# A change to a kernel

A Trainium2 kernel in raw Bass for eight cores. Each change is traced through the code before it is run; then its result is given, and at the end why.

## The inputs

From the reference program:

~~~python
D_MODEL = 2048
BATCH = 1
SEQ = 8192
DEPTH = 1
DEC_BATCH = 32
DEC_SEQ = 4
PAST_LEN = 16384
D_MIX = D_MODEL
D_ATTN = D_MIX // 2
D_CHUNK = D_MIX - D_ATTN
HEAD_DIM = 64
N_HEADS_A = D_ATTN // HEAD_DIM
CHUNK = 128
GROUP_WIDTH_B = 128
N_GROUPS_B = D_CHUNK // GROUP_WIDTH_B
DILATIONS = ((128, 1), (512, 4), (2048, 16))
MAX_WINDOW = 2048
BLOCK = 128
ROPE_THETA = 10000.0
EPS = 1e-6
NEG_INF = -1e30
SPLITS = (D_ATTN, 2 * D_ATTN, 3 * D_ATTN, 4 * D_ATTN, 4 * D_ATTN + D_CHUNK, 4 * D_ATTN + 2 * D_CHUNK)
D_IN = 4 * D_ATTN + 3 * D_CHUNK
def setup_inputs(seed: int = 0) -> dict:
    key = jax.random.key(seed)
    ks = jax.random.split(key, 14)
    wb = min(MAX_WINDOW, PAST_LEN)
    nrm = jax.random.normal
    f32 = jnp.float32
    return {
        'x_prompt': nrm(ks[0], (BATCH, SEQ, D_MODEL), f32),
        'x_sample': nrm(ks[1], (DEC_BATCH, DEC_SEQ, D_MODEL), f32),
        'cache_k': nrm(ks[2], (DEPTH, DEC_BATCH, wb, N_HEADS_A, HEAD_DIM), f32),
        'cache_v': nrm(ks[3], (DEPTH, DEC_BATCH, wb, N_HEADS_A, HEAD_DIM), f32),
        'norm_g': 1.0 + 0.02 * nrm(ks[4], (DEPTH, D_MODEL), f32),
        'w_in': nrm(ks[5], (DEPTH, D_MODEL, D_IN), f32) * D_MODEL ** -0.5,
        'ln_g': 1.0 + 0.02 * nrm(ks[6], (DEPTH, D_CHUNK), f32),
        'ln_b': 0.02 * nrm(ks[7], (DEPTH, D_CHUNK), f32),
        'w_s': nrm(ks[8], (DEPTH, N_GROUPS_B, CHUNK, CHUNK), f32) * CHUNK ** -0.5,
        'b_s': 1.0 + 0.02 * nrm(ks[9], (DEPTH, N_GROUPS_B, CHUNK), f32),
        'w_out': nrm(ks[10], (DEPTH, D_MIX, D_MODEL), f32) * D_MIX ** -0.5,
        'final_g': 1.0 + 0.02 * nrm(ks[11], (D_MODEL,), f32),
    }
~~~

## The kernel

This version passes the check below. Parts that the changes do not touch are left out, as marked.

~~~python
import numpy as np
from contextlib import ExitStack
import concourse.bass as bass
import concourse.mybir as mybir
from concourse.bass_utils import run_bass_kernel_spmd
F32, BF16 = mybir.dt.float32, mybir.dt.bfloat16
AF = mybir.ActivationFunctionType
ALU = mybir.AluOpType
AX = mybir.AxisListType
NCORES = 8
D = 2048
DIN = 7168
TOWN = 1024
THALO = 2048
EPS = 1e-6
SCALE = 0.125
C_Q, C_K, C_V, C_GA, C_U, C_VC, C_GB = 0, 1024, 2048, 3072, 4096, 5120, 6144
def sl(start, n, step):
    return slice(start, start + (n - 1) * step + 1, step)
class Arena:
    def __init__(self, ap, nwords):
        self.ap = ap
        self.n = nwords
        self.p = 0
    def f32(self, n):
        self.p = (self.p + 15) // 16 * 16
        a = self.ap[:, self.p:self.p + n]
        self.p += n
        assert self.p <= self.n, ("arena overflow", self.p, self.n)
        return a
    def bf(self, n):
        assert n % 2 == 0
        return self.f32(n // 2).bitcast(BF16)
def blk_rows(n):
    if n < 24:
        return 128, (n % 8) * 128
    return 16, 1024
PIECES = [C_K, C_K + 512, C_V, C_V + 512, C_VC, C_VC + 512, C_U, C_U + 512, C_Q, C_Q + 512]
SLOT = [1, 2, 0, 3, 1, 2, 0, 1, 2, 0]
SLOT_USE = [SLOT[:p].count(SLOT[p]) for p in range(10)]
PREV_PIECE = [max([q for q in range(p) if SLOT[q] == SLOT[p]], default=None) for p in range(10)]
CBLK = [24] + list(range(16, 24))
TSPLIT = ((0, 352), (352, 344), (696, 344))
def tile_list():
    def nat(n, p):
        return (p, n, blk_rows(n)[1], blk_rows(n)[0])
    out = [nat(n, p) for p in range(4) for n in range(8)]
    out += [nat(n, p) for n in range(8, 20) for p in range(4)]
    out += [nat(n, p) for p in range(4) for n in range(20, 25)]
    out += [nat(n, p) for n in CBLK for p in (4, 5)]
    out += [(p, cb, t0, nt) for p in (6, 7) for cb in range(4) for (t0, nt) in TSPLIT]
    out += [nat(n, p) for p in (8, 9) for n in range(16, 25)]
    return out
TILES = tile_list()
NT = len(TILES)
LAST_OF_P = [max(k for k, t in enumerate(TILES) if t[0] == p) for p in range(10)]
FIRST_OF_P = [min(k for k, t in enumerate(TILES) if t[0] == p) for p in range(10)]
ROPES = [k for k, t in enumerate(TILES) if t[0] in (0, 1, 8, 9)]
ROPE_OF = {k: r for r, k in enumerate(ROPES)}
NKR = sum(1 for k in ROPES if TILES[k][0] < 2)
KVT = [k for k, t in enumerate(TILES) if t[0] < 4]
VSCR = [k for k in KVT if TILES[k][0] >= 2 and TILES[k][1] < 24]
VSCR_OF = {k: i for i, k in enumerate(VSCR)}
OWN = [k for k in KVT if TILES[k][1] >= 16]
OWN_OF = {k: i for i, k in enumerate(OWN)}
OWNK = [k for k in OWN if TILES[k][0] < 2]
OWNV = [k for k in OWN if TILES[k][0] >= 2]
LAST_READ = {n: max(k for k in KVT if TILES[k][1] == n) for n in range(25)}
LAST_ROPE_OF_BLK = {n: max(ROPE_OF[k] for k in KVT if TILES[k][1] == n and TILES[k][0] < 2) for n in range(25)}
MULS = [k for k, t in enumerate(TILES) if t[0] in (6, 7)]
MUL_OF = {k: q for q, k in enumerate(MULS)}
FIRST_MID = next(k for k, t in enumerate(TILES) if t[1] == 8)
GCOLS = [('b', 0), ('b', 1)]
# ... lines 74 to 76 left out
GTILES = [(kind, c, t0, nt) for (kind, c) in GCOLS for (t0, nt) in TSPLIT]
NG = len(GTILES)
GPIECES = [(kind, 2 * q) for q in range(4) for kind in ('b', 'a')]
GPIECE_LAST = [max(g for g, t in enumerate(GTILES) if t[0] == kind and t[1] in (c, c + 1)) for (kind, c) in GPIECES]
def order_p():
    ev = [('W', 0), ('W', 1)]
    st = dict(x=0, s=0, t=0, fr=0)
    def build(n):
        while st['x'] <= min(n + 2, 24):
            ev.append(('X', st['x']))
            st['x'] += 1
            if st['x'] <= 2:
                ev.append(('S', st['s']))
                st['s'] += 1
        while st['s'] <= min(n + 1, 24):
            ev.append(('S', st['s']))
            st['s'] += 1
        ev.append(('T', n))
        st['t'] = n + 1
    roped = []
    muls = []
    for k, (p, b, t0, nt) in enumerate(TILES):
# ... lines 99 to 144 left out
        if k >= FIRST_OF_P[6] + 4 and muls:
            ev.append(('D', muls.pop(0)))
            if len(muls) > 1:
                ev.append(('D', muls.pop(0)))
        if k == FIRST_OF_P[7]:
            ev.append(('TQ', 0))
    while roped:
        ev.append(('F', ROPE_OF[roped.pop(0)]))
    return ev
ORDERP = order_p()
def order_a():
    ss = [(0, 0), (1, 0)]
    for it in range(32):
        ss += [(it, 1), (it, 2), (it, 3), (it, 4)]
        if it % 2 == 1 and it + 3 < 32:
            ss.append((it // 2 + 2, 0))
    chunks = [(g, j) for g in range(NG - 3) for j in range(16)]
    ev, pos, gpos, late, made = [], 2, 0, [], 0
    for u in range(160):
        h, i = u // 20, u % 20
        if h >= 1 and i == 0:
            ev.append(('QZ', h))
        ev.append(('QK', u))
        if made < len(late) and late[made][0] <= u:
            ev.append(('GY', late[made][1]))
            made += 1
        n = len(chunks) * (u + 1) // 160
        while gpos < n:
            g, j = chunks[gpos]
            m = min(n - gpos, 16 - j)
            ev.append(('G', g, j, j + m))
            gpos += m
            if j + m == 16:
                ev.append(('GE', g))
                late.append((u + 1, g))
        if u >= 2:
            ev.append(('PV', u - 2))
        if h >= 1 and i == 1:
            ev.append(('XC', h - 1))
        if h >= 1 and i == 2:
            ev.append(('FIN', h - 1))
        if late and made and not (h >= 1 and i in (1, 2)):
            ev.append(('GM', late.pop(0)[1]))
            made -= 1
        if h >= 1 and i == 4:
            ev.append(('WO', h - 1))
        if u >= 1 and u % 10 != 9 and pos < len(ss):
            ev.append(('SS',) + ss[pos])
            pos += 1
            if pos == len(ss):
                ev.append(('WO', 8))
        if gpos >= 16 * (GPIECE_LAST[5] + 1) and ('WO', 9) not in ev:
            ev.append(('WO', 9))
    ev += [('PV', 158), ('PV', 159), ('XC', 7)]
    ev += [('GY', g) for _, g in late[made:]]
    ev += [('GM', g) for _, g in late]
    for g in range(NG - 3, NG):
        ev += [('G', g, 0, 16), ('GE', g), ('GY', g)]
        if g == NG - 3:
            ev.append(('FIN', 7))
    ev += [('GM', g) for g in range(NG - 3, NG)]
    assert pos == len(ss), (pos, len(ss))
    order = [e[0] + str(e[1]) for e in ev if e[0] in ('GE', 'GY', 'GM')]
    assert all(order.index('GY%d' % g) < order.index('GE%d' % (g + 1)) for g in range(NG - 1))
    return ev
ORDERA = order_a()
def build_program():
    nc = bass.Bass("TRN2", target_bir_lowering=False)
    def din(name, shape, dt=F32):
        return nc.dram_tensor(name, list(shape), dt, kind="ExternalInput").ap()
    def dout(name, shape, dt=F32):
        return nc.dram_tensor(name, list(shape), dt, kind="ExternalOutput").ap()
# ... lines 217 to 242 left out
    kscr = nc.dram_tensor("kscr", [4, 1024, 1024], BF16, kind="Internal").ap()
    cvscr = nc.dram_tensor("cvscr", [4, 1024, 1024], BF16, kind="Internal").ap()
    woscr = nc.dram_tensor("woscr", [D, D], BF16, kind="Internal").ap()
    vscr = nc.dram_tensor("vscr", [3072, 8 * 192], BF16, kind="Internal").ap()
    w_in_v = w_in.rearrange("(j p) c -> p j c", p=128)
    w_out_v = woscr.rearrange("(j p) c -> p j c", p=128)
    NW = 53200
    with ExitStack() as es:
        arena_t = es.enter_context(nc.sbuf_tensor("arena", [128, NW], F32))
        ps = es.enter_context(nc.psum_tensor("ps", [128, 4096], F32))
        psb = ps[:, :].bitcast(BF16)
        def sem(name):
            return es.enter_context(nc.semaphore(name))
        def sems(name, n):
            return [sem("%s%d" % (name, i)) for i in range(n)]
        A = Arena(arena_t, NW)
        ident = A.bf(128)
# ... lines 260 to 263 left out
        KT = A.bf(8 * 3072).rearrange("p (h t) -> p h t", h=8)
# ... lines 265 to 267 left out
        QTA = A.bf(8 * 1040).rearrange("p (h t) -> p h t", h=8)
        CT = A.bf(8 * 1040).rearrange("p (h t) -> p h t", h=8)
# ... lines 270 to 280 left out
        A.p = aq_mark
# ... lines 282 to 286 left out
        A.p = aq_mark
# ... lines 288 to 291 left out
        A.p = s3_mark
# ... lines 293 to 301 left out
        A.p = s3_mark
# ... lines 303 to 308 left out
        A.p = wm_mark
        mtab = A.bf(5 * 512).rearrange("p (m f) -> p m f", m=5)
        masks = A.bf(288).rearrange("p (b m q) -> p b m q", b=4, m=9)
        QsBD = A.bf(4 * 8 * 8).rearrange("p (b h q) -> p b h q", b=4, h=8)
# ... lines 313 to 318 left out
        A.p = ln_mark
        Vt = A.bf(37 * 192).rearrange("p (m c) -> p m c", m=37)
        KTsP = A.bf(8 * 128).rearrange("p (h t) -> p h t", h=8)
        A.p = s3_mark
        PTf = [A.bf(512) for _ in range(3)]
        QZ = A.bf(2 * 1024).rearrange("p (e t) -> p e t", e=2)
        KTc = [A.bf(8 * 128).rearrange("p (m c) -> p m c", m=8) for _ in range(2)]
        rD = A.f32(1024)
        gx = A.f32(352)
        gc = A.f32(352)
        gy = [A.bf(352) for _ in range(3)]
        assert A.p <= wm_mark
        wg_marks = [r_mark + 4096, r_mark + 6144, r_mark + 8192]
        WG = []
        for a in wg_marks:
            A.p = a
            WG.append(A.bf(16 * 256).rearrange("p (j c) -> p j c", j=16))
        Kc, Vc, WoK = [], [], []
        for a in (r_mark + 10240, r_mark + 2048):
            A.p = a
            Kc.append(A.bf(8 * 256).rearrange("p (m c) -> p m c", m=8))
            Vc.append(A.bf(8 * 256).rearrange("p (m c) -> p m c", m=8))
            A.p = a
            WoK += [A.bf(2048), A.bf(2048)]
        A.p = wg_marks[2]
        WoG = [A.bf(2048), A.bf(2048)]
        A.p = r_mark
        XYc = [A.f32(1024) for _ in range(2)]
        A.p = xnT_mark
# ... lines 348 to 350 left out
        A.p = ln_mark
        fgb = A.f32(2048)
        def wo_rows(j):
            if 8 <= j < 15:
                return [KT[:, j - 8, 0:1024], KT[:, j - 8, 1024:2048]]
            if j == 15 or j < 2:
                a = {15: 0, 0: 2, 1: 4}[j]
                return [KT[:, a, 2048:3072], KT[:, a + 1, 2048:3072]]
            r = WoK[j - 2] if j < 6 else WoG[j - 6]
            return [r[:, 0:1024], r[:, 1024:2048]]
        XY = ps[:, 0:2048].rearrange("p (e t) -> p e t", e=2)
        pkt = psb[:, 7 * 1024:7 * 1024 + 512].rearrange("p (m c) -> p m c", m=4)
        pSs = [ps[:, 7 * 512 + 256 + 96 * i:7 * 512 + 256 + 96 * i + 72].rearrange("p (m q) -> p m q", m=9) for i in range(2)]
        pNs = [ps[:, 7 * 512 + 256 + 96 * i + 72:7 * 512 + 256 + 96 * i + 80] for i in range(2)]
        pDs = [ps[:, 7 * 512 + 256 + 96 * i + 80:7 * 512 + 256 + 96 * i + 88] for i in range(2)]
        s_const = sem("const_in")
        s_gbc = sem("gbc_in")
        s_xin = sems("x_in", 2)
# ... lines 369 to 378 left out
        s_nat = sem("nat_full")
# ... lines 380 to 400 left out
        s_vcn = sem("vc_norm_done")
# ... lines 402 to 410 left out
        s_qs = sem("qsbd_done")
        s_vin = sems("v_in", 3)
# ... lines 413 to 426 left out
        s_pt = sem("pt_done")
        s_pv = sem("pv_done")
        s_ln = sem("ln_done")
        s_rd = sem("rd_done")
        s_fm = sem("fin_mul_done")
        s_kc = sems("kc_in", 2)
        s_vc = sems("vc_in", 2)
        s_strs = sem("s_tr_done")
        s_ktc = sem("s_ktc_done")
        s_sqk = sem("s_qk_done")
        s_sexp = sem("s_exp_done")
        s_sm = sem("s_mask_done")
        s_ssum = sem("s_sum_done")
        s_spv = sem("s_pv_done")
        s_srd = sem("s_rd_done")
        s_sos = sem("s_os_done")
        s_sout = sem("s_out_done")
        s_wo = sems("wo_in", 16)
        s_pck = sem("cache_k_cast")
        s_pcv = sem("cache_v_cast")
        s_pcw = sem("w_out_cast")
# ... lines 448 to 457 left out
        def x_src(n):
            if n < 16:
                return x_halo[n * 128:(n + 1) * 128, :]
            return x_own[(n - 16) * 128:(n - 15) * 128, :] if n < 24 else x_samp[:, :]
        def own_src(b):
            return x_own[b * 128:(b + 1) * 128, :] if b < 8 else x_samp[:, :]
        def own_rows(b):
            return 128 if b < 8 else 16
        def nbank(k):
            return ps[:, (4 + k % 2) * 512:(5 + k % 2) * 512]
        def pst_of(n):
            return psb[:, (n % 2) * 2048:(n % 2 + 1) * 2048].rearrange("p (j t) -> p j t", j=16)
        def pk_of(r):
            s = r % 2
            return psb[:, (6 + s) * 1024:(6 + s) * 1024 + 512].rearrange("p (i t) -> p i t", i=4)
        def rope_bufs(r):
            s = r % 2
            return (raw[s], rt[s], rtmp[s], rob[s]) if r < NKR else (rawq[s], rtq[s], rtmpq[s], robq[s])
        def rope_tab(k):
            p, n, t0, nt = TILES[k]
            return tabs[n % 8] if p < 2 else tabq[:, n - 16, :]
        def rope_dst(k):
            p, n, t0, nt = TILES[k]
            h4 = 4 * (p % 2)
            if p >= 8:
                return QTA[:, h4:h4 + 4, t0:t0 + nt]
            if n == 24:
                return KTs[:, h4:h4 + 4, 0:16]
            lt = n * 128 if n < 16 else 2048 + t0
            return KT[:, h4:h4 + 4, lt:lt + 128]
        def mix_ps(pos):
            return ps[:, (pos % 2) * 1024:(pos % 2) * 1024 + 8 * own_rows((pos - 1) % 9)].rearrange("p (g t) -> p g t", g=8)
        def ps_unit(u):
            return ps[:, (4 + u % 2) * 512:(5 + u % 2) * 512]
        def gbank(g):
            return ps[:, 6 * 512:6 * 512 + GTILES[g][3]]
        def gpiece(g):
            kind, c, t0, nt = GTILES[g]
            return GPIECES.index((kind, c // 2 * 2)), 128 * (c % 2)
# ... lines 497 to 523 left out
        def unit_mask(u):
            i = u % 20
            return mtab[:, 0 if i < 4 else 1 if i == 4 else 2 if i < 12 else 3 if i < 16 else 4, :]
        def tensor_program(E):
            E.wait_ge(s_const, 32)
            for ev in ORDERP:
                if ev[0] == 'T':
# ... lines 531 to 537 left out
                    for j in range(16):
                        ins = E.transpose(out=pst[:, j, 0:nt], in_=xn[n % 2][0:nt, j * 128:(j + 1) * 128], identity=ident[0:nt, 0:nt])
                    ins.then_inc(s_tr, 1)
                elif ev[0] == 'N':
                    k = ev[1]
# ... lines 543 to 549 left out
                    W = Wst[SLOT[p]]
                    for j in range(16):
                        if p in (6, 7):
                            ins = E.matmul(out=nbank(k)[:, 0:nt], lhsT=W[:, j, b * 128:(b + 1) * 128], rhs=xnT[:, j, t0:t0 + nt], start=(j == 0), stop=(j == 15))
                        else:
                            ins = E.matmul(out=nbank(k)[0:nt, :], lhsT=xnT[:, j, t0:t0 + nt], rhs=W[:, j, :], start=(j == 0), stop=(j == 15))
                    ins.then_inc(s_nat, 1)
                elif ev[0] == 'F':
                    r = ev[1]
# ... lines 559 to 563 left out
                    for i in range(4):
                        ins = E.transpose(out=pk[:, i, 0:nt], in_=rope_bufs(r)[3][0:nt, i * 128:(i + 1) * 128], identity=ident[0:nt, 0:nt])
                    ins.then_inc(s_ktr, 1)
                elif ev[0] == 'M':
                    pos = ev[1]
# ... lines 569 to 572 left out
                    else:
                        E.wait_ge(s_vcn, pos)
                    E.wait_ge(s_wm, 32)
                    if pos >= 2:
                        E.wait_ge(s_mixd, pos - 1)
                    for g in range(8):
                        if b < 8:
                            ins = E.matmul(out=mix_ps(pos)[:, g, :], lhsT=vcn[:, b, g * 128:(g + 1) * 128], rhs=WmT[:, g, :], start=True, stop=True)
                        else:
                            ins = E.matmul(out=mix_ps(pos)[:, g, :], lhsT=vcn[0:16, 8, g * 128:(g + 1) * 128], rhs=WmS[0:16, g, :], start=True, stop=True)
                    ins.then_inc(s_mix, 1)
            E.wait_ge(s_kt, len(ROPES))
            E.wait_ge(s_natf, NT)
            E.wait_ge(s_vsd2, 2)
            E.wait_ge(s_mixd, 9)
            for ev in ORDERA:
                if ev[0] == 'QK':
# ... lines 590 to 597 left out
                    for kt, qs, c, nq in unit_scores(u):
                        ins = E.matmul(out=ps_unit(u)[:, c:c + 2 * nq].rearrange("p (e q) -> p e q", e=2), lhsT=KT[:, hp, kt], rhs=QZ[:, :, qs], start=True, stop=True)
                    ins.then_inc(s_qk, 1)
                elif ev[0] == 'PV':
                    u = ev[1]
# ... lines 603 to 606 left out
                    if u % 20 == 0:
                        E.wait_ge(s_vin[0], 16 * (hp + 1))
                    if u % 20 == 4:
                        E.wait_ge(s_vin[1], 16 * (hp + 1))
                    if u % 20 == 12:
                        E.wait_ge(s_vin[2], 48 * (hp + 1))
                    E.wait_ge(s_pt, u + 1)
                    for e in range(2):
                        for n, (vt, pc, oc) in enumerate(unit_values(u, e)):
                            ins = E.matmul(out=XY[:, e, oc], lhsT=Vt[:, vt, 64 * e:64 * e + 128], rhs=PTf[u % 3][:, pc], start=(u % 20 == 0 and n < 2), stop=False, skip_group_check=True)
                    ins.then_inc(s_pv, 1)
                elif ev[0] == 'G':
                    g, j0, j1 = ev[1], ev[2], ev[3]
                    kind, c, t0, nt = GTILES[g]
                    w, cs = gpiece(g)
                    if j0 == 0:
                        E.wait_ge(s_wg[w % 3], 16 * (w // 3 + 1))
                        if g >= 1:
                            E.wait_ge(s_gx, g)
                    for j in range(j0, j1):
                        ins = E.matmul(out=gbank(g), lhsT=WG[w % 3][:, j, cs:cs + 128], rhs=xnT[:, j, t0:t0 + nt], start=(j == 0), stop=(j == 15))
                    if j1 == 16:
                        ins.then_inc(s_g, 1)
                elif ev[0] == 'SS' and ev[2] in (1, 2):
                    it, half = ev[1], ev[2] - 1
                    qi, sub = it // 2, it % 2
                    E.wait_ge(s_kc[qi % 2], 16 * (qi // 2 + 1))
                    if half:
                        E.wait_ge(s_ktc, 2 * it + 1)
                    elif it >= 1:
                        E.wait_ge(s_sos, it)
                    for m in range(4):
                        ins = E.transpose(out=pkt[:, m, :], in_=Kc[qi % 2][:, 4 * half + m, 128 * sub:128 * sub + 128], identity=ident)
                    ins.then_inc(s_strs, 1)
                elif ev[0] == 'SS' and ev[2] == 3:
                    it = ev[1]
                    b, hp = it // 2 % 4, it // 8 * 2 + it % 2
                    s = it % 2
                    E.wait_ge(s_ktc, 2 * it + 2)
                    E.wait_ge(s_qs, 10)
                    if it >= 2:
                        E.wait_ge(s_sexp, it - 1)
                    for m in range(8):
                        E.matmul(out=pSs[s][:, m, :], lhsT=KTc[s][:, m, :], rhs=QsBD[:, b, hp, :], start=True, stop=True)
                    E.matmul(out=pSs[s][:, 8, :], lhsT=KTsP[:, hp, :], rhs=QsBD[:, b, hp, :], start=True, stop=True).then_inc(s_sqk, 1)
                elif ev[0] == 'SS' and ev[2] == 4:
                    it = ev[1]
                    b, hp = it // 2 % 4, it // 8 * 2 + it % 2
                    qi, sub, s = it // 2, it % 2, it % 2
                    E.wait_ge(s_sm, it + 1)
                    E.wait_ge(s_vc[qi % 2], 16 * (qi // 2 + 1))
                    if it >= 2:
                        E.wait_ge(s_sos, it - 1)
                    for m in range(8):
                        E.matmul(out=pNs[s], lhsT=Vc[qi % 2][:, m, 128 * sub:128 * sub + 128], rhs=PTs[s][:, m, :], start=(m == 0), stop=False)
                    E.matmul(out=pNs[s], lhsT=Vs[0:16, hp * 128:hp * 128 + 128], rhs=PTs[s][0:16, 8, :], start=False, stop=True)
                    E.wait_ge(s_ssum, it + 1)
                    E.matmul(out=pDs[s], lhsT=onesf, rhs=PTsum[s][:, 0:8], start=True, stop=True).then_inc(s_spv, 1)
            for b in range(9):
                nt = own_rows(b)
# ... lines 667 to 669 left out
                if b == 1:
                    E.wait_ge(s_exp, 160)
                    E.wait_ge(s_gx, NG)
                    E.wait_ge(s_sos, 32)
                if b >= 2:
                    E.wait_ge(s_yf, b - 1)
# ... lines 676 to 679 left out
                for n, (q, j) in enumerate(parts):
                    if b == 0 and q == 0:
# ... lines 682 to 684 left out
                        if j == 0:
                            E.wait_ge(s_fm, 32)
                        E.wait_ge(s_wo[j], 32 if j in (15, 0, 1) else 16)
                    lh = QTA[:, j, b * 128:b * 128 + nt] if j < 8 else CT[:, j - 8, b * 128:b * 128 + nt]
                    rh = wo_rows(j)[q // 2][:, (q % 2) * 512:(q % 2 + 1) * 512]
                    ins = E.matmul(out=po[0:nt, q * 512:(q + 1) * 512], lhsT=lh, rhs=rh, start=(j == 8), stop=(j == 7))
                ins.then_inc(s_po, 1)
        def scalar_program(E):
            for ev in ORDERP:
# ... lines 694 to 703 left out
                elif ev[0] == 'T':
# ... lines 705 to 707 left out
                    if 8 <= n < 24:
                        E.wait_ge(s_nat, LAST_READ[n - 8] + 1)
                    E.activation(out=xnT[:, 0:8, tok0:tok0 + nt], in_=pst_of(n)[:, 0:8, 0:nt], func=AF.Copy).then_inc(s_xa, 1)
                elif ev[0] == 'F':
# ... lines 712 to 714 left out
                    if r == NKR:
                        E.wait_ge(s_vcn, 8)
                        E.wait_ge(s_vcs, 16)
                    E.activation(out=rope_dst(ROPES[r]), in_=pk_of(r)[:, :, 0:nt], func=AF.Copy).then_inc(s_kt, 1)
                elif ev[0] == 'E':
                    k = ev[1]
                    p, n, t0, nt = TILES[k]
                    cc = 512 * (p % 2)
                    E.wait_ge(s_nat, k + 1)
                    if k in ROPE_OF:
                        r = ROPE_OF[k]
# ... lines 726 to 777 left out
            for ev in ORDERA:
                if ev[0] == 'QK':
                    u = ev[1]
                    if u == 0:
                        E.wait_ge(s_ktr, len(ROPES))
                    E.wait_ge(s_qk, u + 1)
                    if u >= 3:
                        E.wait_ge(s_pv, u - 2)
                    E.activation(out=PTf[u % 3], in_=ps_unit(u), func=AF.Exp, scale=SCALE).then_inc(s_exp, 1)
                elif ev[0] == 'XC':
                    hp = ev[1]
                    E.wait_ge(s_pv, 20 * (hp + 1))
                    if hp >= 1:
                        E.wait_ge(s_fm, 4 * hp)
# ... lines 792 to 814 left out
                elif ev[0] == 'SS' and ev[2] == 3:
                    it = ev[1]
                    s = it % 2
                    E.wait_ge(s_sqk, it + 1)
                    if it >= 2:
                        E.wait_ge(s_spv, it - 1)
                    E.activation(out=PTs[s], in_=pSs[s], func=AF.Exp, scale=SCALE).then_inc(s_sexp, 1)
            for b in range(9):
                nt = own_rows(b)
# ... lines 824 to 829 left out
        def vector_program(E):
            E.wait_ge(s_gbc, 16)
            for ev in ORDERP:
# ... lines 833 to 843 left out
                elif ev[0] == 'T':
# ... lines 845 to 847 left out
                    if 8 <= n < 24:
                        E.wait_ge(s_nat, LAST_READ[n - 8] + 1)
                    E.tensor_copy(out=xnT[:, 8:16, tok0:tok0 + nt], in_=pst_of(n)[:, 8:16, 0:nt]).then_inc(s_xb, 1)
                elif ev[0] == 'E' and ev[1] in ROPE_OF:
# ... lines 852 to 858 left out
                    SN = tb[0:nt, 64:96].unsqueeze(1).to_broadcast([nt, 8, 32])
                    SP = tb[0:nt, 96:128].unsqueeze(1).to_broadcast([nt, 8, 32])
# ... lines 861 to 865 left out
                    if r >= 2:
                        E.wait_ge(s_rob, r - 1)
                        ok = [o for o in OWNK if ROPE_OF[o] <= r - 2]
                        if ok:
                            E.wait_ge(s_rof, len(ok))
                    E.tensor_tensor(out=tm4[0:nt, :, 0, :], in0=rw4[0:nt, :, 1, :], in1=SN, op=ALU.mult).then_inc(s_rtmp, 1)
                    E.tensor_tensor(out=tm4[0:nt, :, 1, :], in0=rw4[0:nt, :, 0, :], in1=SP, op=ALU.mult).then_inc(s_rtmp, 1)
# ... lines 873 to 877 left out
                elif ev[0] == 'E' and TILES[ev[1]][0] == 5:
# ... lines 879 to 895 left out
                    if pos >= 3:
                        E.wait_ge(s_vcn, pos - 2)
                    if pos == 2:
                        E.wait_ge(s_vns, 1)
# ... lines 900 to 914 left out
                elif ev[0] == 'M':
# ... lines 916 to 919 left out
                    if pos == 0:
                        E.wait_ge(s_kt, NKR)
                        E.wait_ge(s_rof, len(OWNK))
                    if b < 8:
                        E.tensor_tensor(out=CT[:, :, b * 128:(b + 1) * 128], in0=mix_ps(pos), in1=bsb, op=ALU.add).then_inc(s_mixd, 1)
# ... lines 925 to 927 left out
                elif ev[0] == 'D':
# ... lines 929 to 935 left out
                    E.tensor_tensor(out=c, in0=c, in1=sil[q % 5][:, 0:nt], op=ALU.mult).then_inc(s_tm, 1)
            E.memset(QsBD.rearrange("p b h q -> p (b h q)"), 0.0).then_inc(s_qs, 1)
            E.wait_ge(s_kt, len(ROPES))
            E.memset(QZ[64:128, 0], 0.0).then_inc(s_qz, 1)
            E.memset(QZ[0:64, 1], 0.0).then_inc(s_qz, 1)
            for h in range(2):
                E.tensor_copy(out=QZ[64 * h:64 * h + 64, h], in_=QTA[64 * h:64 * h + 64, 0, 0:1024]).then_inc(s_qzc, 1)
            E.memset(KTsP.rearrange("p h t -> p (h t)"), 0.0).then_inc(s_qs, 1)
            E.wait_ge(s_qs, 2)
            for b in range(4):
                E.tensor_copy(out=QsBD[0:64, b, :, 0:4], in_=QTA[0:64, :, 1024 + 4 * b:1028 + 4 * b]).then_inc(s_qs, 1)
                E.tensor_copy(out=QsBD[64:128, b, :, 4:8], in_=QTA[64:128, :, 1024 + 4 * b:1028 + 4 * b]).then_inc(s_qs, 1)
            E.tensor_copy(out=KTsP[:, :, 0:16], in_=KTs).then_inc(s_qs, 1)
            E.wait_ge(s_mkin, 16)
            E.wait_ge(s_mtin, 16)
            for ev in ORDERA:
# ... lines 952 to 956 left out
                elif ev[0] == 'XC':
                    hp = ev[1]
                    E.wait_ge(s_pv, 20 * (hp + 1))
                    if hp >= 1:
                        E.wait_ge(s_fm, 4 * hp)
# ... lines 962 to 980 left out
                elif ev[0] == 'GM':
# ... lines 982 to 985 left out
                    if kind == 'b':
                        a = CT[:, c, t0:t0 + nt]
                        E.tensor_tensor(out=a, in0=a, in1=y, op=ALU.mult).then_inc(s_gm, 1)
                    else:
                        E.wait_ge(s_fm, 4 * (c + 1))
                        nq = min(nt, 1024 - t0)
                        if nq < nt:
                            E.tensor_copy(out=SGs[:, c, :], in_=y[:, nq:nt]).then_inc(s_sgs, 1)
                        a = QTA[:, c, t0:t0 + nq]
                        E.tensor_tensor(out=a, in0=a, in1=y[:, 0:nq], op=ALU.mult).then_inc(s_gm, 1)
                elif ev[0] == 'SS' and ev[2] in (1, 2):
                    it, half = ev[1], ev[2] - 1
                    E.wait_ge(s_strs, 2 * it + half + 1)
                    if it >= 2:
                        E.wait_ge(s_sqk, it - 1)
                    E.tensor_copy(out=KTc[it % 2][:, 4 * half:4 * half + 4, :], in_=pkt).then_inc(s_ktc, 1)
                elif ev[0] == 'SS' and ev[2] == 3:
                    it = ev[1]
                    b, s = it // 2 % 4, it % 2
                    E.wait_ge(s_sexp, it + 1)
                    E.tensor_tensor(out=PTs[s], in0=PTs[s], in1=masks[:, b], op=ALU.mult).then_inc(s_sm, 1)
                    E.wait_ge(s_sm, it + 1)
                    E.tensor_reduce(out=PTsum[s][:, 0:8], in_=PTs[s].rearrange("p m q -> p q m"), axis=AX.X, op=ALU.add).then_inc(s_ssum, 1)
                elif ev[0] == 'SS' and ev[2] == 4:
                    it = ev[1]
                    s = it % 2
# ... lines 1012 to 1014 left out
                    if it >= 2:
                        E.wait_ge(s_sout, 2 * (it - 1))
                    E.tensor_tensor(out=os_[s][:, 0:8], in0=pNs[s], in1=rDs[s][:, 0:8], op=ALU.mult).then_inc(s_sos, 1)
            E.wait_ge(s_sgs, 8)
            E.wait_ge(s_sout, 64)
# ... lines 1020 to 1036 left out
                E.scalar_tensor_tensor(out=yf[s][0:nt, :], in0=yf[s][0:nt, :], scalar=sm[0:nt, c + 3:c + 4], in1=fgb[0:nt, :],
                                       op0=ALU.mult, op1=ALU.mult).then_inc(s_yn, 1)
        def load_gate(E, w):
            kind, c = GPIECES[w]
            c0 = (C_GB if kind == 'b' else C_GA) + 128 * c
            E.dma_start(out=WG[w % 3], in_=w_in_v[:, :, c0:c0 + 256]).then_inc(s_wg[w % 3], 16)
        def load_cache(E, qi, src, dst, sg):
            s = qi % 2
            b, qd = qi % 4, qi // 4
            cs = slice(256 * qd, 256 * qd + 256)
            E.dma_start(out=dst[s], in_=src[b, :, cs].rearrange("(r i) c -> i r c", r=8)).then_inc(sg[s], 16)
        def cast_cache(E, src, dst, b, sg):
            E.dma_start(out=dst[b, 0:512, :].rearrange("(r i) c -> r i c", r=4), in_=src[b, 1536:2048, :].rearrange("(i r) c -> r i c", r=4)).then_inc(sg, 16)
            E.dma_start(out=dst[b, 512:1024, :].rearrange("(r i) c -> r i c", r=4), in_=src[b].rearrange("(i r) c -> r i c", r=16)[0:4]).then_inc(sg, 16)
        def gpsimd_program(E):
            E.dma_start(out=ident, in_=ident_d).then_inc(s_const, 16)
            E.dma_start(out=onesf, in_=ones_d).then_inc(s_const, 16)
            for q in range(2):
                E.memset(vbf[q][:, :, 1, :], 1.0).then_inc(s_v1, 1)
            for ev in ORDERP:
                if ev[0] == 'W':
# ... lines 1058 to 1060 left out
                    if p >= 4:
                        E.wait_ge(s_nat, LAST_OF_P[PREV_PIECE[p]] + 1)
                    E.dma_start(out=Wst[SLOT[p]], in_=w_in_v[:, :, PIECES[p]:PIECES[p] + 512]).then_inc(s_win[SLOT[p]], 16)
                elif ev[0] == 'E' and ev[1] in ROPE_OF:
# ... lines 1065 to 1068 left out
                    C = rope_tab(k)[0:nt, 0:64].unsqueeze(1).to_broadcast([nt, 8, 64])
# ... lines 1070 to 1093 left out
                elif ev[0] == 'PG':
                    if ev[1] == 0:
                        E.wait_ge(s_mixd, 9)
                        E.wait_ge(s_tm, len(MULS))
                        E.dma_start(out=mtab.rearrange("p m f -> p (m f)"), in_=mtab_d).then_inc(s_mtin, 16)
                        E.dma_start(out=masks.rearrange("p b m q -> p (b m q)"), in_=masks_d).then_inc(s_mkin, 16)
                        E.wait_ge(s_nat, LAST_OF_P[7] + 1)
                        for w in range(2):
                            load_gate(E, w)
                    elif ev[1] == 1:
                        E.wait_ge(s_nat, LAST_OF_P[8] + 1)
                        E.wait_ge(s_pck, 128)
                        load_cache(E, 0, kscr, Kc, s_kc)
                        E.wait_ge(s_pcv, 128)
                        load_cache(E, 0, cvscr, Vc, s_vc)
                        load_gate(E, 2)
                    else:
                        E.wait_ge(s_nat, NT)
                        load_cache(E, 1, kscr, Kc, s_kc)
                        load_cache(E, 1, cvscr, Vc, s_vc)
                elif ev[0] == 'CI':
                    E.wait_ge(s_xfree, 1)
                    E.dma_start(out=WmT.rearrange("p g t -> p (g t)"), in_=wsT).then_inc(s_wm, 16)
                    E.dma_start(out=WmS[0:16].rearrange("p g t -> p (g t)"), in_=wsS).then_inc(s_wm, 16)
                elif ev[0] == 'R':
                    pos = ev[1]
# ... lines 1120 to 1122 left out
                    if pos == 0:
                        E.tensor_tensor(out=vco[0][0:16, :], in0=vco[0][0:16, :], in1=lnb[0:16, :], op=ALU.add).then_inc(s_vsf, 1)
                    else:
                        if pos == 1:
                            E.wait_ge(s_nat, LAST_OF_P[3] + 1)
                        E.tensor_tensor(out=vcn[:, b, :], in0=vco[pos % 2], in1=lnb, op=ALU.add).then_inc(s_vcn, 1)
            E.wait_ge(s_pcw, 64)
            for ev in ORDERA:
                if ev[0] == 'SS' and ev[2] == 0:
                    qi = ev[1]
                    E.wait_ge(s_strs, 4 * (qi - 1))
                    load_cache(E, qi, kscr, Kc, s_kc)
                    E.wait_ge(s_spv, 2 * (qi - 1))
                    load_cache(E, qi, cvscr, Vc, s_vc)
                elif ev[0] == 'SS' and ev[2] == 4:
                    it = ev[1]
                    b, hp, s = it // 2 % 4, it // 8 * 2 + it % 2, it % 2
                    E.wait_ge(s_sos, it + 1)
                    for e in range(2):
                        a = QTA[64 * e:64 * e + 64, hp, 1024 + 4 * b:1028 + 4 * b]
                        E.tensor_copy(out=a, in_=os_[s][64 * e:64 * e + 64, 4 * e:4 * e + 4]).then_inc(s_sout, 1)
                elif ev[0] == 'FIN':
                    hp = ev[1]
                    E.wait_ge(s_rd, hp + 1)
                    for e in range(2):
                        npp = slice(64 * e, 64 * e + 64)
                        for par in range(2):
                            cs = slice(512 * par, 512 * par + 512)
                            E.tensor_tensor(out=QTA[npp, hp, sl(par, 512, 2)], in0=XYc[e][npp, cs], in1=rD[npp, cs], op=ALU.mult).then_inc(s_fm, 1)
                elif ev[0] == 'GE':
                    for w in range(3, 8):
# ... lines 1154 to 1156 left out
                elif ev[0] == 'WO':
                    if ev[1] < 7:
                        E.wait_ge(s_qk, 20 * (ev[1] + 1))
                    elif ev[1] == 8:
                        E.wait_ge(s_spv, 32)
                    else:
                        E.wait_ge(s_g, GPIECE_LAST[5] + 1)
                    for j in {0: (8,), 1: (9, 15), 2: (10,), 3: (11, 0), 4: (12,), 5: (13, 1), 6: (14,), 8: (2, 3, 4, 5), 9: (6, 7)}[ev[1]]:
                        halves = wo_rows(j)
                        if j in (15, 0, 1):
                            for q in range(2):
                                E.dma_start(out=halves[q], in_=w_out_v[:, j, 1024 * q:1024 * q + 1024]).then_inc(s_wo[j], 16)
                        else:
                            whole = KT[:, j - 8, 0:2048] if j >= 8 else WoK[j - 2] if j < 6 else WoG[j - 6]
                            E.dma_start(out=whole, in_=w_out_v[:, j, :]).then_inc(s_wo[j], 16)
        def sync_program(E):
            E.dma_start(out=gbc, in_=norm_g.partition_broadcast(128)).then_inc(s_gbc, 16)
            for ev in ORDERP:
                if ev[0] == 'X':
                    n = ev[1]
                    nt = blk_rows(n)[0]
                    if n == 2:
# ... lines 1179 to 1185 left out
                elif ev[0] == 'E':
# ... lines 1187 to 1189 left out
                    if k in VSCR_OF:
                        v = VSCR_OF[k]
                        E.wait_ge(s_vbf, v + 1)
                        E.dma_start(out=vscr[n * 128:n * 128 + 128, (p % 2) * 768:(p % 2) * 768 + 768], in_=vbf[v % 2].rearrange("p h a c -> p (h a c)")).then_inc(s_vs[v % 2], 16)
                    if k in OWN_OF:
                        o = OWN_OF[k]
# ... lines 1196 to 1198 left out
                        else:
                            dst = v_own[t0:t0 + 128, cc:cc + 512] if n < 24 else v_samp[:, cc:cc + 512]
                            E.wait_ge(s_vf, OWNV.index(k) + 1)
                        E.dma_start(out=dst, in_=of[o % 3][0:nt, :]).then_inc(s_of[o % 3], 16)
                elif ev[0] == 'CI':
                    E.wait_ge(s_kt, NKR)
# ... lines 1205 to 1211 left out
                    E.dma_start(out=bsb.rearrange("p g t -> p (g t)"), in_=b_s.partition_broadcast(128)).then_inc(s_cin, 16)
                    E.wait_ge(s_vsf, 1)
                    E.dma_start(out=vc_samp[:, :], in_=vco[0][0:16, :]).then_inc(s_vcs, 16)
                elif ev[0] == 'TQ':
                    E.wait_ge(s_mix, 9)
                    E.dma_start(out=tabq.rearrange("p b f -> p (b f)"), in_=tab_d[:, 16 * 128:25 * 128]).then_inc(s_tq, 16)
            for hp in range(8):
                if hp == 0:
                    E.wait_ge(s_vcn, 8)
                else:
                    E.wait_ge(s_pv, 20 * hp - 16)
                cs = slice(hp * 192, hp * 192 + 192)
                E.dma_start(out=Vt[:, 0:16, :], in_=vscr[0:2048, cs].rearrange("(k r) c -> k r c", r=16)).then_inc(s_vin[0], 16)
                if hp >= 1:
                    E.wait_ge(s_pv, 20 * hp - 8)
                E.dma_start(out=Vt[:, 16:25, :], in_=vscr[1920:3072, cs].rearrange("(m p) c -> p m c", p=128)).then_inc(s_vin[1], 16)
                if hp >= 1:
                    E.wait_ge(s_pv, 20 * hp)
                for m in range(3):
                    E.dma_start(out=Vt[:, 25 + 4 * m:29 + 4 * m, :], in_=vscr[1536 + 512 * m:2048 + 512 * m, cs].rearrange("(k r) c -> k r c", r=4)).then_inc(s_vin[2], 16)
            E.wait_ge(s_pv, 160)
            E.dma_start(out=fgb, in_=final_g.partition_broadcast(128)).then_inc(s_fg, 16)
            E.wait_ge(s_g, NG)
            for b in range(11):
                if b < 9:
                    nt = own_rows(b)
# ... lines 1238 to 1241 left out
                if b >= 2:
# ... lines 1243 to 1245 left out
                    E.wait_ge(s_yn, o + 1)
                    E.dma_start(out=dst, in_=yf[o % 2][0:nt, :]).then_inc(s_yo[o % 2], 16)
            E.wait_ge(s_yo[0], 16 * 5)
            E.wait_ge(s_yo[1], 16 * 4)
        block = es.enter_context(nc.Block())
        @block.tensor
        def _(E):
            tensor_program(E)
        @block.scalar
        def _(E):
            scalar_program(E)
        @block.vector
        def _(E):
            vector_program(E)
        @block.gpsimd
        def _(E):
            gpsimd_program(E)
        @block.sync
        def _(E):
            sync_program(E)
    return nc
def _host_constants(c):
    half = 32
# ... lines 1269 to 1279 left out
        cs, sn = np.cos(ang).astype(np.float32), np.sin(ang).astype(np.float32)
# ... lines 1281 to 1297 left out
    ident = np.eye(128, dtype=np.float32)
# ... lines 1299 to 1312 left out
_CACHE = {}
def kernel(x_prompt, x_sample, cache_k, cache_v, norm_g, w_in, ln_g, ln_b, w_s, b_s, w_out, final_g):
# ... lines 1315 to 1328 left out
    ident, ones, masks = _static_constants()
# ... lines 1330 to 1357 left out
    R = res.results
# ... lines 1359 to 1368 left out
~~~

## The check

Each version is built for the chip and then run in the instruction-level simulator with its race detector on. The run must end, and the outputs must be finite and agree with the reference within bounds. A version can fail by a data race, a semaphore race, a deadlock, NaN or inf, wrong values, a read of memory that it has not written, or a refusal by the build. The simulator fills memory that was never written with NaN and refuses most reads of bytes that still belong to an earlier tile. The race detector takes semaphore waits and drains, with what follows from them, as order. Queue order serves between TensorE's matmuls and transposes, except in the row-tile case below; on another engine it does not order a compute instruction's write after an earlier compute instruction's read, whatever the distance. It also counts as data races, when nothing orders them, two engines on one PSUM bank and 32-partition quadrant, reads included; two matmuls from different row tiles of one tiling mode into one bank and quadrant; and two Pool instructions in which different Q7 cores both read or both write the same 16 partitions, the cores being counted from each operand's start partition. A wait on an engine's compute instruction covers its earlier compute instructions. Most reads of SBUF or PSUM bytes last written under another tensor's name are refused, padding included.

## Change 1, to the kernel above

~~~diff
--- before.py
+++ after.py
@@ -155,7 +155,7 @@
 def order_a():
     ss = [(0, 0), (1, 0)]
     for it in range(32):
-        ss += [(it, 1), (it, 2), (it, 3), (it, 4)]
+        ss += [(it, 3), (it, 4)]
         if it % 2 == 1 and it + 3 < 32:
             ss.append((it // 2 + 2, 0))
     chunks = [(g, j) for g in range(NG - 3) for j in range(16)]
@@ -188,7 +188,7 @@
             made -= 1
         if h >= 1 and i == 4:
             ev.append(('WO', h - 1))
-        if u >= 1 and u % 10 != 9 and pos < len(ss):
+        if u >= 1 and u % 2 == 1 and pos < len(ss):
             ev.append(('SS',) + ss[pos])
             pos += 1
             if pos == len(ss):
@@ -322,7 +322,6 @@
         A.p = s3_mark
         PTf = [A.bf(512) for _ in range(3)]
         QZ = A.bf(2 * 1024).rearrange("p (e t) -> p e t", e=2)
-        KTc = [A.bf(8 * 128).rearrange("p (m c) -> p m c", m=8) for _ in range(2)]
         rD = A.f32(1024)
         gx = A.f32(352)
         gc = A.f32(352)
@@ -336,7 +335,7 @@
         Kc, Vc, WoK = [], [], []
         for a in (r_mark + 10240, r_mark + 2048):
             A.p = a
-            Kc.append(A.bf(8 * 256).rearrange("p (m c) -> p m c", m=8))
+            Kc.append(A.bf(2 * 1024).rearrange("p (s t) -> p s t", s=2))
             Vc.append(A.bf(8 * 256).rearrange("p (m c) -> p m c", m=8))
             A.p = a
             WoK += [A.bf(2048), A.bf(2048)]
@@ -359,7 +358,6 @@
             r = WoK[j - 2] if j < 6 else WoG[j - 6]
             return [r[:, 0:1024], r[:, 1024:2048]]
         XY = ps[:, 0:2048].rearrange("p (e t) -> p e t", e=2)
-        pkt = psb[:, 7 * 1024:7 * 1024 + 512].rearrange("p (m c) -> p m c", m=4)
         pSs = [ps[:, 7 * 512 + 256 + 96 * i:7 * 512 + 256 + 96 * i + 72].rearrange("p (m q) -> p m q", m=9) for i in range(2)]
         pNs = [ps[:, 7 * 512 + 256 + 96 * i + 72:7 * 512 + 256 + 96 * i + 80] for i in range(2)]
         pDs = [ps[:, 7 * 512 + 256 + 96 * i + 80:7 * 512 + 256 + 96 * i + 88] for i in range(2)]
@@ -431,8 +429,6 @@
         s_fm = sem("fin_mul_done")
         s_kc = sems("kc_in", 2)
         s_vc = sems("vc_in", 2)
-        s_strs = sem("s_tr_done")
-        s_ktc = sem("s_ktc_done")
         s_sqk = sem("s_qk_done")
         s_sexp = sem("s_exp_done")
         s_sm = sem("s_mask_done")
@@ -627,27 +623,16 @@
                         ins = E.matmul(out=gbank(g), lhsT=WG[w % 3][:, j, cs:cs + 128], rhs=xnT[:, j, t0:t0 + nt], start=(j == 0), stop=(j == 15))
                     if j1 == 16:
                         ins.then_inc(s_g, 1)
-                elif ev[0] == 'SS' and ev[2] in (1, 2):
-                    it, half = ev[1], ev[2] - 1
-                    qi, sub = it // 2, it % 2
-                    E.wait_ge(s_kc[qi % 2], 16 * (qi // 2 + 1))
-                    if half:
-                        E.wait_ge(s_ktc, 2 * it + 1)
-                    elif it >= 1:
-                        E.wait_ge(s_sos, it)
-                    for m in range(4):
-                        ins = E.transpose(out=pkt[:, m, :], in_=Kc[qi % 2][:, 4 * half + m, 128 * sub:128 * sub + 128], identity=ident)
-                    ins.then_inc(s_strs, 1)
                 elif ev[0] == 'SS' and ev[2] == 3:
                     it = ev[1]
                     b, hp = it // 2 % 4, it // 8 * 2 + it % 2
                     s = it % 2
-                    E.wait_ge(s_ktc, 2 * it + 2)
-                    E.wait_ge(s_qs, 10)
-                    if it >= 2:
-                        E.wait_ge(s_sexp, it - 1)
+                    E.wait_ge(s_kc[it // 2 % 2], 16 * (it // 4 + 1))
+                    E.wait_ge(s_qs, 11)
+                    if it >= 1:
+                        E.wait_ge(s_sos, it)
                     for m in range(8):
-                        E.matmul(out=pSs[s][:, m, :], lhsT=KTc[s][:, m, :], rhs=QsBD[:, b, hp, :], start=True, stop=True)
+                        E.matmul(out=pSs[s][:, m, :], lhsT=Kc[it // 2 % 2][:, it % 2, 128 * m:128 * m + 128], rhs=QsBD[:, b, hp, :], start=True, stop=True)
                     E.matmul(out=pSs[s][:, 8, :], lhsT=KTsP[:, hp, :], rhs=QsBD[:, b, hp, :], start=True, stop=True).then_inc(s_sqk, 1)
                 elif ev[0] == 'SS' and ev[2] == 4:
                     it = ev[1]
@@ -993,12 +978,6 @@
                             E.tensor_copy(out=SGs[:, c, :], in_=y[:, nq:nt]).then_inc(s_sgs, 1)
                         a = QTA[:, c, t0:t0 + nq]
                         E.tensor_tensor(out=a, in0=a, in1=y[:, 0:nq], op=ALU.mult).then_inc(s_gm, 1)
-                elif ev[0] == 'SS' and ev[2] in (1, 2):
-                    it, half = ev[1], ev[2] - 1
-                    E.wait_ge(s_strs, 2 * it + half + 1)
-                    if it >= 2:
-                        E.wait_ge(s_sqk, it - 1)
-                    E.tensor_copy(out=KTc[it % 2][:, 4 * half:4 * half + 4, :], in_=pkt).then_inc(s_ktc, 1)
                 elif ev[0] == 'SS' and ev[2] == 3:
                     it = ev[1]
                     b, s = it // 2 % 4, it % 2
@@ -1040,11 +1019,12 @@
             kind, c = GPIECES[w]
             c0 = (C_GB if kind == 'b' else C_GA) + 128 * c
             E.dma_start(out=WG[w % 3], in_=w_in_v[:, :, c0:c0 + 256]).then_inc(s_wg[w % 3], 16)
-        def load_cache(E, qi, src, dst, sg):
-            s = qi % 2
-            b, qd = qi % 4, qi // 4
-            cs = slice(256 * qd, 256 * qd + 256)
-            E.dma_start(out=dst[s], in_=src[b, :, cs].rearrange("(r i) c -> i r c", r=8)).then_inc(sg[s], 16)
+        def load_cache_v(E, qi):
+            cs = slice(256 * (qi // 4), 256 * (qi // 4) + 256)
+            E.dma_start(out=Vc[qi % 2], in_=cvscr[qi % 4, :, cs].rearrange("(r i) c -> i r c", r=8)).then_inc(s_vc[qi % 2], 16)
+        def load_cache_kt(E, qi):
+            cs = slice(256 * (qi // 4), 256 * (qi // 4) + 256)
+            E.dma_start_transpose(out=Kc[qi % 2], in_=kscr[qi % 4, :, cs]).then_inc(s_kc[qi % 2], 16)
         def cast_cache(E, src, dst, b, sg):
             E.dma_start(out=dst[b, 0:512, :].rearrange("(r i) c -> r i c", r=4), in_=src[b, 1536:2048, :].rearrange("(i r) c -> r i c", r=4)).then_inc(sg, 16)
             E.dma_start(out=dst[b, 512:1024, :].rearrange("(r i) c -> r i c", r=4), in_=src[b].rearrange("(i r) c -> r i c", r=16)[0:4]).then_inc(sg, 16)
@@ -1102,15 +1082,12 @@
                             load_gate(E, w)
                     elif ev[1] == 1:
                         E.wait_ge(s_nat, LAST_OF_P[8] + 1)
-                        E.wait_ge(s_pck, 128)
-                        load_cache(E, 0, kscr, Kc, s_kc)
                         E.wait_ge(s_pcv, 128)
-                        load_cache(E, 0, cvscr, Vc, s_vc)
+                        load_cache_v(E, 0)
                         load_gate(E, 2)
                     else:
                         E.wait_ge(s_nat, NT)
-                        load_cache(E, 1, kscr, Kc, s_kc)
-                        load_cache(E, 1, cvscr, Vc, s_vc)
+                        load_cache_v(E, 1)
                 elif ev[0] == 'CI':
                     E.wait_ge(s_xfree, 1)
                     E.dma_start(out=WmT.rearrange("p g t -> p (g t)"), in_=wsT).then_inc(s_wm, 16)
@@ -1130,10 +1107,8 @@
             for ev in ORDERA:
                 if ev[0] == 'SS' and ev[2] == 0:
                     qi = ev[1]
-                    E.wait_ge(s_strs, 4 * (qi - 1))
-                    load_cache(E, qi, kscr, Kc, s_kc)
                     E.wait_ge(s_spv, 2 * (qi - 1))
-                    load_cache(E, qi, cvscr, Vc, s_vc)
+                    load_cache_v(E, qi)
                 elif ev[0] == 'SS' and ev[2] == 4:
                     it = ev[1]
                     b, hp, s = it // 2 % 4, it // 8 * 2 + it % 2, it % 2
@@ -1169,6 +1144,15 @@
                         else:
                             whole = KT[:, j - 8, 0:2048] if j >= 8 else WoK[j - 2] if j < 6 else WoG[j - 6]
                             E.dma_start(out=whole, in_=w_out_v[:, j, :]).then_inc(s_wo[j], 16)
+        def load_v(E, hp, part):
+            cs = slice(hp * 192, hp * 192 + 192)
+            if part == 0:
+                E.dma_start(out=Vt[:, 0:16, :], in_=vscr[0:2048, cs].rearrange("(k r) c -> k r c", r=16)).then_inc(s_vin[0], 16)
+            elif part == 1:
+                E.dma_start(out=Vt[:, 16:25, :], in_=vscr[1920:3072, cs].rearrange("(m p) c -> p m c", p=128)).then_inc(s_vin[1], 16)
+            else:
+                for m in range(3):
+                    E.dma_start(out=Vt[:, 25 + 4 * m:29 + 4 * m, :], in_=vscr[1536 + 512 * m:2048 + 512 * m, cs].rearrange("(k r) c -> k r c", r=4)).then_inc(s_vin[2], 16)
         def sync_program(E):
             E.dma_start(out=gbc, in_=norm_g.partition_broadcast(128)).then_inc(s_gbc, 16)
             for ev in ORDERP:
@@ -1215,20 +1199,21 @@
                 elif ev[0] == 'TQ':
                     E.wait_ge(s_mix, 9)
                     E.dma_start(out=tabq.rearrange("p b f -> p (b f)"), in_=tab_d[:, 16 * 128:25 * 128]).then_inc(s_tq, 16)
-            for hp in range(8):
-                if hp == 0:
-                    E.wait_ge(s_vcn, 8)
-                else:
-                    E.wait_ge(s_pv, 20 * hp - 16)
-                cs = slice(hp * 192, hp * 192 + 192)
-                E.dma_start(out=Vt[:, 0:16, :], in_=vscr[0:2048, cs].rearrange("(k r) c -> k r c", r=16)).then_inc(s_vin[0], 16)
-                if hp >= 1:
-                    E.wait_ge(s_pv, 20 * hp - 8)
-                E.dma_start(out=Vt[:, 16:25, :], in_=vscr[1920:3072, cs].rearrange("(m p) c -> p m c", p=128)).then_inc(s_vin[1], 16)
-                if hp >= 1:
-                    E.wait_ge(s_pv, 20 * hp)
-                for m in range(3):
-                    E.dma_start(out=Vt[:, 25 + 4 * m:29 + 4 * m, :], in_=vscr[1536 + 512 * m:2048 + 512 * m, cs].rearrange("(k r) c -> k r c", r=4)).then_inc(s_vin[2], 16)
+            E.wait_ge(s_vcn, 8)
+            for part in range(3):
+                load_v(E, 0, part)
+            E.wait_ge(s_pck, 128)
+            E.wait_ge(s_nat, LAST_OF_P[8] + 1)
+            load_cache_kt(E, 0)
+            E.wait_ge(s_nat, NT)
+            load_cache_kt(E, 1)
+            for ev in ORDERA:
+                if ev[0] == 'PV' and ev[1] < 140 and ev[1] % 20 in (3, 11, 19):
+                    E.wait_ge(s_pv, ev[1] + 1)
+                    load_v(E, ev[1] // 20 + 1, ev[1] % 20 // 8)
+                elif ev[0] == 'SS' and ev[2] == 0:
+                    E.wait_ge(s_sqk, 2 * (ev[1] - 1))
+                    load_cache_kt(E, ev[1])
             E.wait_ge(s_pv, 160)
             E.dma_start(out=fgb, in_=final_g.partition_broadcast(128)).then_inc(s_fg, 16)
             E.wait_ge(s_g, NG)
~~~

### Trace

1. The diff, in order.
- `order_a`: each `it` keeps (it,3) and (it,4). `SS` events are placed on odd `u`.
- Arena: `KTc` is gone, so `rD`, `gx`, `gc` and `gy` move down. `Kc` becomes [128, 2, 1024].
- PSUM and semaphores: `pkt`, `s_strs` and `s_ktc` are gone.
- Tensor: the transposes are removed. Scores read `Kc` directly, waiting on `s_kc`, `s_qs` 11 and `s_sos`.
- Vector: the `KTc` copies are removed.
- Pool: it loads only V. The waits on `s_pck` and `s_strs` leave it.
- Sync: the V loads are restructured along `ORDERA`, and K is loaded by `dma_start_transpose`.

2. Schedule count. `ss` holds 2 + 64 entries, plus loads for `it` = 1, 3, ..., 27, which is 14 loads with qi = 2..15, making 80. `pos` starts at 2, so 78 remain. Odd `u` from 1 to 159 gives 80 places, so the last entry falls at u = 155 and `assert pos == len(ss)` holds. `('WO', 8)` is appended there. The G, GE, GY and GM order does not depend on `ss`, so the second assert is unchanged.

3. Layout of the transposed K. The source `kscr[qi % 4, :, cs]` is [1024, 256] in bf16, and the destination is [128, 2, 1024].
- The old load put row 128r+i at `Kc[i, r, c]`, and scores for block m used columns 128*sub onward.
- With column s*128+p of the source landing at partition p, block s, the new lhsT `Kc[..][:, it % 2, 128 * m:128 * m + 128]` holds keys 128m to 128m+127 of the same head pair. That is the same order as V's `(r i) c -> i r c` and the masks.
- The Trainium skill asks for an HWDGE issuer, a 2-byte dtype, an SBUF destination and a partition count that is a multiple of 16 for a DMA transpose. Sync, bf16, SBUF and 128 meet these.
- The SBUF side steps partitions only in dim 0; later dims stay in the row. How the builder divides 256 columns into two blocks is not printed. The shapes admit the natural reading, and that is a residual risk.

4. Could two transposes corrupt each other? The skill's DMA page warns about different descriptor streams in flight together. All printed DMA transposes are issued from sync, one stream, and the remaining transposes are on TensorE. Ordinary DMAs beside a transpose need nothing.

5. Is `kscr` fully written before the read? `cast_cache` issues two DMAs per b, rows 0:512 and 512:1024, each adding 16. Four b give 128, and sync has `E.wait_ge(s_pck, 128)` before qi 0, so all rows have landed. The call sites are left out, but the same count previously gated Pool.

6. `Kc` bytes at first load. `Kc[0]` sits at r_mark+10240 for 1024 words, as before (2*1024 bf16 equals 8*256 bf16). Sync waits `LAST_OF_P[8] + 1` for qi 0 and `NT` for qi 1, the same `s_nat` values Pool used. Pool also had `s_mixd` 9 and `s_tm` in front. Do they matter here? The three 4096-word areas implied by r_mark up to +12288 fit `Wst` slots 0 to 2: piece 8 uses slot 2 and piece 9 slot 0, both read only by TensorE, whose completion `s_nat` reports. The declarations are left out, so this is inference.

7. `Kc` reuse. For qi = 2 sync waits `s_sqk` 2, so its 0 and 1 have been read. For qi = 9 it waits 16, covering its 14 and 15, the users of qi 7. For qi = 15 it waits 28, covering its 26 and 27. TensorE waits `16 * (it // 4 + 1)`: it = 0 gives 16, it = 4 gives 32, it = 31 gives 128, and eight loads per slot give exactly 128. Each later increment is issued only after matmuls that followed the earlier wait, so no wait can be met by a mixture of loads.

8. `Vc` reuse keeps `s_spv` 2*(qi-1). `WoK` overwrites `Kc` and `Vc` after `s_spv` 32, which follows every K read and every K landing.

9. Bank 7. Scores of `it` write after `s_sos >= it`. That means the division of it-1, which reads `pNs`, has finished, and so have the exponential and the `pDs` read before it. Values matmuls wait `s_sm` it+1, which follows the exponential of the same `it`. Does a start flag spoil a partial sum? `pNs` finishes its group before `pDs` starts, and the scores are single matmuls. The dropped `s_sexp` wait is implied by the `s_sos` chain.

10. `s_qs` total: 1 (`QsBD` memset) + 1 (`KTsP` memset) + 8 + 1 = 11. The raised wait now covers the `KTsP` copy, which the removed `s_ktc` wait used to cover. Reachable and complete.

11. Moved scratch. After `PTf` (768 words) and `QZ` (1024), `rD` takes offsets 1792 to 2816, exactly the old `KTc` bytes. `gx`, `gc` and `gy` now use 2816 to 4048, earlier `rD` and `gx` bytes.
- Chunks advance 4.5 per u, so GE 0 comes at u = 3, earlier than the former first `rD` write after head 0. Could an old-phase reader still be active?
- The gate result follows G 0 on TensorE, which has waited `s_kt` for all ropes, `s_natf` NT, `s_mixd` 9 and `s_wg`. The `s_wg` load was issued by Pool after `s_mixd` 9 and `s_tm` len(MULS), so `sil` readers are done. `s_rof` is waited by vector before `s_mixd`, and the `s_vcs` wait precedes the Q ropes, hence `s_kt`.
- The overlaid declarations and some DMA waits are left out, so this closes only for those visible chains.

12. V loads. Events PV 3, 11 and 19 wait `s_pv` 4, 12 and 20 and load parts 0, 1 and 2 (3//8, 11//8, 19//8) of the next head. The old waits 20hp-16, 20hp-8 and 20hp agree. The last, PV 139, loads part 2 of head 7. The semaphore totals are unchanged.

13. Can sync stall the rest? Every new sync wait in `ORDERA` names a TensorE event at the same place or earlier in that order, and TensorE waits only on loads issued at earlier events. For example, sync's load of qi 2 follows (1,4), while it = 4 needs it later. Vector's SS 3 waits scalar's SS 3, which waits TensorE's SS 3; TensorE's SS 4 follows these. Pool's FIN and SS waits also look backward. The waits before the loop (`s_vcn`, `s_pck`, `s_nat`) come from the first phase. No cycle forms.

14. Weighing. No definite fault was found. The riskiest new access is the transposed write of `Kc`, closed by `E.wait_ge(s_sqk, 2 * (ev[1] - 1))` before reuse and `s_kc` before the read. Left over are the builder's treatment of the two-block transpose destination (a refusal or wrong layout) and the moved scratch over unseen buffers. The forecast is a pass.

Verdict before the run: it passes the check (chance of passing: 77 in 100).

### Result

The version passed the check. It also gave the right result on a Trainium2 chip.

## Why change 1 passed

A near version failed with a data race:

~~~text
RaceCondition: Single-core race (core 0)
READ(arena) without proper synchronization with prior op WRITE(arena) which is DVE instruction #415, but this READ is only synchronized with DVE instructions through #414.
Prior Instruction I-10915 : DVE TensorCopy out=[dt.bfloat16@arena_set+105248:[[106400, 128], [128, 8], [1, 16]]] in=[dt.bfloat16@arena_set+512:[[106400, 128], [1, 128]]]  update:S[qsbd_done]++1
[cut]
~~~

From that version to this one:

~~~diff
--- before.py
+++ after.py
@@ -629,5 +629,5 @@
                     s = it % 2
                     E.wait_ge(s_kc[it // 2 % 2], 16 * (it // 4 + 1))
-                    E.wait_ge(s_qs, 10)
+                    E.wait_ge(s_qs, 11)
                     if it >= 1:
                         E.wait_ge(s_sos, it)
~~~

The tightest place is the `KTsP` operand of the ninth score matmul. Vector raises `s_qs` 11 times: the `QsBD` memset, the `KTsP` memset, eight `QsBD` copies, and last the copy `E.tensor_copy(out=KTsP[:, :, 0:16], in_=KTs)`.

The kernel before change 1 also waited only for 10, yet `E.wait_ge(s_ktc, 2 * it + 2)` stood beside it. Vector's `KTc` copies come after that last copy in its program, and by the check's rule a wait on an engine's compute instruction covers its earlier compute instructions. The change removes those copies and that wait. At `it` = 0 the `s_sos` wait is skipped too, so `E.wait_ge(s_qs, 11)` has to cover the copy.

With 10, the near version failed: the prior write is a DVE TensorCopy of shape [128, 8, 16] that updates `qsbd_done`, instruction #415, while the read is ordered only through #414. Those are the eleventh and tenth increments. The reader is cut from the message; it is likely the matmul with `lhsT=KTsP[:, hp, :]`.

The rule comes from the check and the message: where this semaphore alone orders the reader, the wait must reach the increment of the last producer.

The trace in hindsight. The forecast was right. Step 10 decided it: 1 + 1 + 8 + 1 = 11, and it saw that the removed `s_ktc` wait had covered the `KTsP` copy. Step 14 nevertheless named the transposed `Kc` write as the riskiest access, not this one.



The simulator pass and the chip's right result settle step 3's doubt about the two-block transpose destination. Steps 6 and 11 rested on left-out buffer declarations; the race detector found nothing there on the simulated run, and the chip run gave right values, which alone does not prove the order.

To carry over. When a change removes an engine's later instructions and the waits on them, check whether those waits also covered an earlier producer on that engine, and recount each remaining threshold up to the last increment, especially in the first trip where a conditional wait is skipped.
